# A change to a kernel

A Trainium2 kernel in raw Bass for eight cores. Each change is traced through the code before it is run; then its result is given, and at the end why.

## The inputs

From the reference program:

~~~python
D_MODEL = 1024
BATCH = 1
SEQ = 1024
DEPTH = 1
D_MIX = D_MODEL
CONV_WIDTH = D_MIX // 2
CONV_K = 3
ATTN_HEADS = 8
HEAD_DIM = 64
ATTN_WIDTH = ATTN_HEADS * HEAD_DIM
IDX_HEADS = 8
IDX_DIM = 64
TOPK_MAX = 256
Q_BLOCK = 128
GROUP_DIM = 64
N_GROUPS = D_MIX // GROUP_DIM
NORM_EPS = 1e-6
NEG_INF = -1e30
IN_SPLIT_SIZES = (CONV_WIDTH, CONV_WIDTH, CONV_WIDTH, CONV_WIDTH,
                  ATTN_WIDTH, ATTN_WIDTH, ATTN_WIDTH, ATTN_WIDTH,
                  IDX_HEADS * IDX_DIM, IDX_DIM, IDX_HEADS)
IN_COLS = sum(IN_SPLIT_SIZES)
kernel_name = "hybrid_shortconv_dsa_alibi_adaln"
_drawn_inputs = setup_inputs
def setup_inputs(seed: int = 0) -> dict:
    key = jax.random.key(seed)
    ks = jax.random.split(key, 12)
    f32 = jnp.float32
    x = jax.random.normal(ks[0], (BATCH, SEQ, D_MODEL), f32)
    c = jax.random.normal(ks[1], (BATCH, D_MODEL), f32)
    w_ada = jax.random.normal(ks[2], (DEPTH, D_MODEL, 3 * D_MODEL), f32) * (0.5 * D_MODEL ** -0.5)
    b_ada = jax.random.normal(ks[3], (DEPTH, 3 * D_MODEL), f32) * 0.02
    w_in = jax.random.normal(ks[4], (DEPTH, D_MODEL, IN_COLS), f32) * (D_MODEL ** -0.5)
    conv_w = jax.random.normal(ks[5], (DEPTH, CONV_K, CONV_WIDTH), f32) * (CONV_K ** -0.5)
    conv_b = jax.random.normal(ks[6], (DEPTH, CONV_WIDTH), f32) * 0.02
    idx_k_gain = 1.0 + 0.02 * jax.random.normal(ks[7], (DEPTH, IDX_DIM), f32)
    idx_k_bias = 0.02 * jax.random.normal(ks[8], (DEPTH, IDX_DIM), f32)
    mix_norm_gain = 1.0 + 0.02 * jax.random.normal(ks[9], (DEPTH, D_MIX), f32)
    w_out = jax.random.normal(ks[10], (DEPTH, D_MIX, D_MODEL), f32) * (D_MIX ** -0.5)
    final_gain = 1.0 + 0.02 * jax.random.normal(ks[11], (D_MODEL,), f32)
    return {"x": x, "c": c, "w_ada": w_ada, "b_ada": b_ada, "w_in": w_in,
            "conv_w": conv_w, "conv_b": conv_b, "idx_k_gain": idx_k_gain,
            "idx_k_bias": idx_k_bias, "mix_norm_gain": mix_norm_gain,
            "w_out": w_out, "final_gain": final_gain}
def setup_inputs(seed=0):
    import zlib
    import numpy as np
    out = dict(_drawn_inputs(seed))
    spreads = {}
    factors = {'conv_b': 8.0,
     'idx_k_gain': 4.777,
     'idx_k_bias': 5.523,
     'mix_norm_gain': 8.0,
     'final_gain': 2.824}
    for name, (base, spread) in spreads.items():
        noise = np.random.default_rng([zlib.crc32(name.encode()), seed]).standard_normal(out[name].shape)
        drawn = base * np.exp(spread * noise) if base else spread * noise
        out[name] = __import__('jax').numpy.asarray(drawn.astype(out[name].dtype))
    for name, factor in factors.items():
        out[name] = (out[name] * factor).astype(out[name].dtype)
    return out
~~~

## The kernel

This version passes the check below. Parts that the changes do not touch are left out, as marked.

~~~python
from contextlib import ExitStack
import concourse.bass as bass
from concourse import mybir
CORES = 8
P = 128
S = 1024
DM = 1024
KT = DM // P
NT = S // P
HALF = 512
HD = 64
HEADS = 8
# ... lines 13 to 25 left out
COL = {"cb": 0, "cc": 512, "cx": 1024, "cz": 1536, "q": 2048, "k": 2560, "v": 3072, "az": 3584, "qi": 4096}
# ... lines 27 to 37 left out
STREAM = (["k0", "k1"] + [f"qi{i}" for i in range(4)] + ["k3"]
          + [f"{n}{i}" for n in ("az", "cz", "cb", "q", "g") for i in range(4)]
          + [n for t in range(CT) for n in (f"cc{t}", f"cx{t}")]
          + [f"g{i}" for i in range(4, KT)] + [f"wo{i}" for i in (0, 1, 2, 3, 4, 7)])
APART = ["wo5", "wo6"]
PLACE = {n: i for i, n in enumerate(STREAM + APART)}
SPLIT = {n: i for i, n in enumerate([n for n in STREAM if n[0] not in "gw"] + [f"wo{i}" for i in range(KT)])}
USED = {n: i for i, n in enumerate(["k0", "k1"] + [f"qi{i}" for i in range(4)] + ["k2"] + list(SPLIT)[6:])}
TAKEN = {1: 0, 0: 1, 2: 2, 3: 3}
def build(nc, xt, xo, vecs, w_ki, w_ada, w_v, w_k2, stream, gate_bias, fgain_in, out):
    with ExitStack() as ctx:
# ... lines 49 to 52 left out
        def sem(name):
            return ctx.enter_context(nc.semaphore(name))
# ... lines 55 to 63 left out
        k_raw, k_sq, z_k, ki_s, qi2, qi_raw, _, over_first = region(
            ("k_raw", [P, S], F32), ("k_sq", [P, NT, HD], F32), ("z_k", [P, NT, HD], F32), ("ki_s", [P, S], F32R),
            ("qi2", [P, PAIRS, 2, 2, P], F32R), ("qi_raw", [P, S], F32), ("before_over", [P, S], F32),
            ("over_first", [P, S], BF16))
# ... lines 68 to 87 left out
        over, c_b = region(("over", [P, S], BF16), ("c_b", [P, HALF], F32))
        sb("region_r", [P, S], F32)
        score = sb("score", [P, S], F32)
        (silu_row,) = region(("silu_row", [P, S], F32))
# ... lines 92 to 132 left out
        ps_l = ps("ps_l", [P, 2, S])
# ... lines 134 to 157 left out
        mod_made = sem("mod_made")
# ... lines 159 to 229 left out
        y_high = sem("y_high")
        y_low = sem("y_low")
        out_mm = sem("out_mm")
        out_added = sem("out_added")
        fin_squared = sem("fin_squared")
        fin_base = sem("fin_base")
        fin_root = sem("fin_root")
        gain_done = sem("gain_done")
        out_done = sem("out_done")
# ... lines 239 to 244 stand in the diff
        own_made = sem("own_made")
        own_high = sem("own_high")
        own_low = sem("own_low")
        k_raw_made = sem("k_raw_made")
        k_scaled = sem("k_scaled")
        ki_bias_mm = sem("ki_bias_mm")
        ki_bias = sem("ki_bias")
        shift_high = sem("shift_high")
        shift_low = sem("shift_low")
# ... lines 254 to 279 left out
        def bank_of_k(c):
            return (in_halves(ps_l[:, 1, :]), ps_p[:], ps_m[:], in_halves(ps_l[:, 1, :]))[c]
        def bank_of_score(i):
            return in_halves(ps_l[:, 0, :]) if i % 2 else ps_p[:]
# ... lines 284 to 291 left out
        def bank_of_v(t):
            return ps_m[:, t, :] if t < 2 else ps_l[:, (t - 2) % 4 // 2, cols(t % 2)]
        def doubled(t):
            return t.rearrange("p (g c n) -> p g c n", c=2, n=HD)
        def ki_parts(a):
            return ps_l[:, 0, :].rearrange("p (t a n) -> p t a n", t=NT, a=2)[:, :, a, :]
# ... lines 298 to 305 left out
        def _(sp):
            sp.dma_start(vec[:], vecs).then_inc(vec_in, 16)
            def load_x(kt):
                sp.dma_start(x_in[:, kt, :], xt[:, kt, :]).then_inc(x_loaded[kt], 16)
            def load(name):
                i = PLACE[name]
                if i >= SLOTS:
                    before = STREAM[i - SLOTS]
                    if before in SPLIT:
                        sp.wait_ge(w_used, USED[before] + 1)
                    else:
                        sp.wait_ge(gate_added, int(before[1:]) + 1)
                sp.dma_start(ring_raw[:, i % SLOTS, :], stream[i]).then_inc(w_loaded[i % SLOTS], 16)
            def load_ada(a, kt):
                if a == 1:
                    sp.wait_ge(mod_made, kt + 1)
                sp.dma_start(ada[:, kt, :], w_ada[a, kt]).then_inc(ada_in[kt], 16)
# ... lines 323 to 335 stand in the diff
            for kt in range(KT):
                load_ada(1, kt)
            for i in range(4):
                load(f"qi{i}")
            load("k3")
            for i in range(4):
                sp.wait_ge(mod_made, KT + i + 1)
                sp.dma_start(wv_raw[:, 2 * i:2 * i + 2, :], w_v[:, 2 * i:2 * i + 2, :]).then_inc(v_in[i], 16)
            for name in STREAM[PLACE["k3"] + 1:]:
# ... lines 345 to 347 left out
                if name == "cx2":
# ... lines 349 to 357 left out
                load(name)
# ... lines 359 to 364 left out
        def _(pool):
# ... lines 366 to 384 left out
            def slab_low(name):
                pool.wait_ge(w_high, SPLIT[name] + 1)
                G.tensor_tensor(part(ring_lo, name), part(ring_raw, name), part(ring_hi, name).bitcast(F32),
                                ALU.subtract).then_inc(w_low, 1)
# ... lines 389 to 391 left out
            slab_low("k0")
            G.tensor_tensor(wi_cat[:, :, HEADS:], wki_raw[:, :, HD:KIW], wi_cat[:, :, 0:HEADS].bitcast(F32),
                            ALU.subtract).then_inc(ki_w_low, 1)
            for h in range(HEADS):
                G.memset(head_scale[:, h:h + 1], ATT_SCALE / SLOPE[h])
            for i in range(BITS):
                G.memset(bits[:, i:i + 1], 1 << (BITS - 1 - i))
            G.memset(bits[:, BITS:BITS + 1], 0)
            slab_low("k1")
            link(G.iota(score[:], pattern=[[1, S]], base=0, channel_multiplier=0, allow_small_or_imprecise_dtypes=True))
            pool.wait_ge(vec_in, 16)
# ... lines 403 to 409 stand in the diff
            for i in range(4):
                pool.wait_ge(wv_high, i + 1)
# ... lines 412 to 418 stand in the diff
            pool.wait_ge(v_mm, NT // 2)
# ... lines 420 to 425 stand in the diff
                if k > 0:
                    pool.wait_ge(gate_added, k)
                G.tensor_tensor(gate_part, gate_part, part(ring_raw, f"g{k}", k=2, n=HALF), ALU.add).then_inc(gate_added, 1)
            def conv_product(t):
                pool.wait_ge(conv_copied, t + 1)
                G.tensor_tensor(conv_in[:, t % 2, :, 0, :], conv_in[:, t % 2, :, 0, :], conv_in[:, t % 2, :, 1, :],
                                ALU.add).then_inc(conv_added, 1)
                pool.wait_ge(conv_added, t + 1)
                G.tensor_tensor(u[:, t * CW:(t + 1) * CW], conv_in[:, t % 2, 0, 0, :], conv_in[:, t % 2, 1, 0, :],
                                ALU.mult).then_inc(u_made, 1)
                pool.wait_ge(u_made, t + 1)
                before = u[:, t * CW:t * CW + HALO]
                G.tensor_scalar(before, before, own[:, 1:2], 0.0, ALU.mult, ALU.add).then_inc(u_clear, 1)
            def conv_taps(t):
                pool.wait_ge(u_clear, t + 1)
                pool.wait_ge(conv_first, t + 1)
                for j in range(2):
                    n = 2 * t + j
                    if n > 0:
                        pool.wait_ge(conv_tap, n)
                    tap = V_CW + j * CT + t
                    G.tensor_scalar(tap_out, u[:, t * CW + j:t * CW + j + P], vec[:, tap:tap + 1], 0.0, ALU.mult,
                                    ALU.add).then_inc(conv_scaled, 1)
# ... lines 449 to 461 stand in the diff
                conv_product(t)
                conv_taps(t)
            for i in range(KT):
                slab_low(f"wo{i}")
        @block.scalar
        def _(act):
            A = nc.scalar
            act.wait_ge(vec_in, 16)
            A.activation(silu_c[:, 0, :], vec[:, V_C:V_C + KT], ACT.Tanh, scale=0.5).then_inc(silu_tanh, 1)
            def square(kt):
                act.wait_ge(x_loaded[kt], 16)
                if kt >= 4:
                    act.wait_ge(x_summed, kt - 3)
                A.activation(sq[:, sq_slot(kt), :], x_in[:, kt, :], ACT.Square).then_inc(x_sq, 1)
            def scaled_high(kt):
                act.wait_ge(mod_made, kt + 1)
                A.activation(h_hi[:, kt, :], x_in[:, kt, :], ACT.Copy, scale=mod[:, 0, kt:kt + 1]).then_inc(h_high, 1)
            def slab_high(name):
                act.wait_ge(*loaded(name))
                A.activation(part(ring_hi, name), part(ring_raw, name), ACT.Copy).then_inc(w_high, 1)
            act.wait_ge(const_step, 1)
            A.activation(tiny[:, 0:1], eps[:], ACT.Sqrt)
            square(0)
            act.wait_ge(silu_spread, 1)
            A.activation(in_halves(silu_row[:]), ps_m[:], ACT.Copy).then_inc(silu_saved, 1)
            scaled_high(0)
# ... lines 488 to 502 stand in the diff
            A.activation(root[:, 0, :], ps_m[:, 0, 0:NT], ACT.Sqrt, scale=1.0 / DM, bias=eps[:, 0:1]).then_inc(r_root, 1)
            act.wait_ge(r_spread, 1)
            A.activation(in_halves(r_all[:]), ps_m[:], ACT.Copy).then_inc(r_copied, 1)
            def keys_high(c):
                act.wait_ge(k_scaled, TAKEN[c] + 1)
                for e in range(2):
                    A.activation(key_view(c, e, True), bank_of_k(c)[rows_of(e), :, :], ACT.Copy).then_inc(k_high, 1)
            def own_shifted(kt):
                if kt == 0:
                    act.wait_ge(own_scaled, 1)
                act.wait_ge(mod_made, KT + kt + 1)
                A.activation(h_raw[:, kt, 0, :], h_raw[:, kt, 0, :], ACT.Identity, scale=mod[:, 0, kt:kt + 1],
                             bias=mod[:, 1, kt:kt + 1]).then_inc(own_made, 1)
            def turned_high(dst, src, turned, done):
                for half in range(2):
                    act.wait_ge(turned, half + 1)
                    A.activation(dst[:, 2 * half:2 * half + 2, :, 0, :], two_pairs(src, half), ACT.Copy).then_inc(done, 1)
            def values_weight_high(i):
                act.wait_ge(v_in[i], 16)
# ... lines 522 to 530 stand in the diff
            A.activation(h_own[:, :, 1, :], h_raw[:, :, 0, :], ACT.Copy).then_inc(own_high, 1)
# ... lines 532 to 539 stand in the diff
            slab_high("qi3")
            act.wait_ge(ki_var, 1)
            A.activation(root_k[:, 0, :], kvar[:], ACT.Sqrt, scale=1.0 / HD, bias=eps[:, 0:1]).then_inc(ki_root, 1)
            keys_high(0)
            slab_high("k3")
            values_weight_high(0)
            values_weight_high(1)
            act.wait_ge(ki_turned, 1)
            for half in range(2):
                A.activation(ki_s[0:HD, cols(half)], ps_l[0:HD, 0, cols(half)], ACT.Identity,
                             bias=vec[0:HD, V_KB:V_KB + 1]).then_inc(ki_high, 1)
            act.wait_ge(w_used, USED["qi3"] + 1)
            A.activation(doubled(qi_raw[:]), groups(ps_p[:, 0, :]).unsqueeze(2).to_broadcast([P, HEADS, 2, HD]),
                         ACT.Copy).then_inc(qi_copied, 1)
            values_weight_high(2)
            turned_high(qi2, ps_p, qi_turned, qi_high)
            for i in range(HEADS):
                act.wait_ge(scored, i + 1)
                A.activation(bank_of_score(i), bank_of_score(i), ACT.Relu).then_inc(relu_done, 1)
                if i == 1:
                    values_weight_high(3)
                if i == 3:
                    slab_high("az0")
                if i == 5:
                    slab_high("az1")
            keys_high(2)
            slab_high("az2")
            slab_high("az3")
            def value_high(t):
# ... lines 569 to 571 left out
                A.activation(v_s[:, t, :, 0:HD], groups(bank_of_v(t)), ACT.Copy, scale=root[:, 1, t:t + 1]).then_inc(v_high, 1)
            def gate_tanh(j, last):
                act.wait_ge(w_used, USED[last] + 1)
                A.activation(z_gate[:, j, :], ps_m[:, j, :], ACT.Tanh, scale=0.5).then_inc(z_tanh, 1)
            def gate_slab(k):
                act.wait_ge(*loaded(f"g{k}"))
                A.activation(part(ring_raw, f"g{k}"), part(ring_raw, f"g{k}"), ACT.Copy,
                             scale=silu_c[:, 2, k:k + 1]).then_inc(gate_scaled, 1)
            slab_high("cz0")
# ... lines 581 to 583 left out
            slab_high("cz1")
            slab_high("cz2")
            gate_tanh(0, "az3")
            slab_high("cz3")
            slab_high("cb0")
            value_high(2)
            slab_high("cb1")
            slab_high("cb2")
            gate_tanh(1, "cz3")
            slab_high("cb3")
            slab_high("q0")
            value_high(3)
            slab_high("q1")
            slab_high("q2")
            act.wait_ge(w_used, USED["cb3"] + 1)
# ... lines 599 to 608 stand in the diff
            slab_high("cc1")
            value_high(6)
            act.wait_ge(bv_summed, 1)
            A.activation(b_v2[0:2, :], ps_p[0:2, 0, :], ACT.Copy).then_inc(bv_taken, 1)
            slab_high("cx1")
            slab_high("cc2")
            value_high(7)
            turned_high(q2, ps_m, q_turned, q_high)
            act.wait_ge(bv_spread, 1)
            A.activation(b_v, ps_p[:, 1, :], ACT.Copy).then_inc(bv_copied, 1)
            def softmax_exp(h):
                act.wait_ge(masked, h + 1)
                A.activation(logit[:, h % 2, :], logit[:, h % 2, :], ACT.Exp, scale=-1.0, bias=neg_max[:, h:h + 1],
                             accum_out=w_sum[:, h:h + 1]).then_inc(exp_done, 1)
            def conv_copy(t):
                act.wait_ge(w_used, USED[f"cx{t}"] + 1)
                if t >= 2:
# ... lines 626 to 634 stand in the diff
                    act.wait_ge(p_turned, 2 * h + half + 1)
                    if h >= 2:
                        act.wait_ge(pv_done, h - 1)
                    A.activation(pt[:, h % 2, 0, cols(half)], ps_l[:, 1, cols(half)], ACT.Copy).then_inc(pt_high, 1)
            def mixed_high(n, first, last, bank):
                act.wait_ge(y_turned, n + 1)
                for kt in range(first, last):
                    A.activation(yt_hi[:, kt, :], bank[:, (kt - first) * P:(kt - first + 1) * P], ACT.Copy,
                                 scale=half_gain[:, kt:kt + 1]).then_inc(y_high, 1)
            def attention_root(pr):
                act.wait_ge(var_done, 2 * (pr + 1) + (1 if pr >= 2 else 0))
                for h in (2 * pr, 2 * pr + 1):
                    last = A.activation(rs[:, 0, 1, h:h + 1], var[:, 1, h:h + 1], ACT.Sqrt, scale=1.0 / HD,
                                        bias=tiny[:, h:h + 1])
                last.then_inc(rs_root, 1)
            def conv_started(t):
                act.wait_ge(u_made, t + 1)
                A.activation(conv_t[:, t * P:(t + 1) * P], u[:, t * CW + 2:t * CW + 2 + P], ACT.Identity,
                             scale=vec[:, V_CW + 2 * CT + t:V_CW + 2 * CT + t + 1],
                             bias=vec[:, V_CB + t:V_CB + t + 1]).then_inc(conv_first, 1)
            for h in range(HEADS):
                turned_p_high(h)
                if 1 <= h < HEADS - 1:
# ... lines 658 to 683 stand in the diff
            slab_high("wo7")
            attention_root(3)
            mixed_high(2, CT + 2, CT + 3, ps_l[:, 1, HALF:])
            mixed_high(3, CT + 3, KT, ps_m[:, 0, :])
            for h in range(2):
                act.wait_ge(out_added, h + 1)
                A.activation(fin_sq[:, h, :], result[:, h, :], ACT.Square, accum_out=fin[:, h:h + 1]).then_inc(fin_squared, 1)
            act.wait_ge(fin_base, 1)
            act.wait_ge(fin_squared, 2)
            A.activation(fin[:, 3:4], fin[:, 1:2], ACT.Sqrt, scale=1.0 / DM, bias=fin[:, 2:3]).then_inc(fin_root, 1)
        @block.vector
        def _(dve):
# ... lines 696 to 707 left out
            def modulate(a, kt, silu):
                dve.wait_ge(ada_in[kt], 16 * (a + 1))
                V.tensor_tensor_reduce(ada[:, kt, :], ada[:, kt, :], silu, 1.0,
                                       vec[:, (V_SCALE, V_SHIFT)[a] + kt:(V_SCALE, V_SHIFT)[a] + kt + 1],
                                       ALU.mult, ALU.add, mod[:, a, kt:kt + 1]).then_inc(mod_made, 1)
            def sum_square(kt):
                dve.wait_ge(x_sq, kt + 1)
                if kt > 1:
                    dve.wait_ge(x_summed, kt - 1)
                V.tensor_tensor(sq[:, 0, :], sq[:, 0, :], sq[:, sq_slot(kt), :], ALU.add).then_inc(x_summed, 1)
            def scaled_low(kt):
                dve.wait_ge(h_high, kt + 1)
                V.scalar_tensor_tensor(h_lo[:, kt, :], x_in[:, kt, :], mod[:, 0, kt:kt + 1], h_hi[:, kt, :].bitcast(F32),
                                       ALU.mult, ALU.subtract).then_inc(h_low, 1)
            silu_bank = ps_m[:].rearrange("p a n -> p (a n)")
            dve.wait_ge(silu_saved, 1)
            modulate(0, 0, silu_bank)
            scaled_low(0)
            dve.wait_ge(const_step, 7)
# ... lines 727 to 737 stand in the diff
            def keys_low(c):
                for e in range(2):
                    dve.wait_ge(k_high, 2 * TAKEN[c] + e + 1)
                    V.tensor_tensor(key_view(c, e, False), bank_of_k(c)[rows_of(e), :, :],
                                    key_view(c, e, True).bitcast(F32), ALU.subtract).then_inc(k_low, 1)
            def turned_low(dst, src, high, done):
                for half in range(2):
                    dve.wait_ge(high, half + 1)
# ... lines 746 to 772 stand in the diff
            dve.wait_ge(own_high, 1)
            V.tensor_tensor(h_own[:, :, 0, :], h_raw[:, :, 0, :], h_own[:, :, 1, :].bitcast(F32),
                            ALU.subtract).then_inc(own_low, 1)
            keys_scaled(0)
            dve.wait_ge(ki_sq, 1)
            V.tensor_reduce(kvar[:], k_sq[:], axis=mybir.AxisListType.X, op=ALU.add).then_inc(ki_var, 1)
            dve.wait_ge(ki_root, 1)
            link(V.reciprocal(root_k[:, 1, :], root_k[:, 0, :]))
            V.tensor_tensor(z_k[:], ki_parts(1), root_k[:, 1, :].unsqueeze(2).to_broadcast([P, NT, HD]),
                            ALU.mult).then_inc(ki_z, 1)
            keys_low(0)
# ... lines 784 to 787 left out
            for half in range(2):
                dve.wait_ge(ki_high, half + 1)
                V.scalar_tensor_tensor(ki_s[HD:P, cols(half)], ps_l[0:HD, 0, cols(half)], vec[0:HD, V_KB:V_KB + 1],
                                       ki_s[0:HD, cols(half)].bitcast(F32), ALU.add, ALU.subtract).then_inc(ki_low, 1)
            turned_low(qi2, ps_p, qi_high, qi_low)
            dve.wait_ge(wi_taken, 1)
            dve.wait_ge(const_done, 1)
            dve.wait_ge(qi_low, 2)
            for i in range(HEADS):
                dve.wait_ge(relu_done, i + 1)
                if i > 0:
# ... lines 799 to 804 stand in the diff
                V.scalar_tensor_tensor(v_s[:, t, :, HD:P], groups(bank_of_v(t)), root[:, 1, t:t + 1],
                                       v_s[:, t, :, 0:HD].bitcast(F32), ALU.mult, ALU.subtract).then_inc(v_low, 1)
            def gate_z(j):
                dve.wait_ge(z_tanh, j + 1)
                V.scalar_tensor_tensor(z_gate[:, j, :], z_gate[:, j, :], 1.0, ps_m[:, j, :], ALU.add,
                                       ALU.mult).then_inc(z_done, 1)
            def queries_scaled():
                dve.wait_ge(w_used, USED["q3"] + 1)
                for half in range(2):
                    four = slice(4 * half, 4 * half + 4)
                    V.tensor_tensor(doubled(q_raw[:, half, :]),
                                    groups(ps_p[:, 1, :])[:, four, :].unsqueeze(2).to_broadcast([P, 4, 2, HD]),
                                    head_scale[:, four].unsqueeze(2).unsqueeze(3).to_broadcast([P, 4, 2, HD]),
                                    ALU.mult).then_inc(q_scaled, 1)
            def gate_sum(k):
                dve.wait_ge(*loaded(f"g{k}"))
                dve.wait_ge(gate_added, k)
                V.scalar_tensor_tensor(gate_part, part(ring_raw, f"g{k}", k=2, n=HALF), silu_c[:, 2, k:k + 1], gate_part,
# ... lines 823 to 829 stand in the diff
                link(V.tensor_scalar(miss[:], cnt[:, 0:1], float(TOPK), lost, ALU.is_lt, ALU.mult))
                link(V.tensor_scalar(cand[:], cand[:], miss[:, 0:1], bits[:, i:i + 1], ALU.bitwise_xor, ALU.bitwise_xor))
# ... lines 832 to 840 stand in the diff
                    step(*of)
            dve.wait_ge(dist_made, 1)
            link(V.tensor_scalar(level[:], cand[:, 0:1].bitcast(F32), NEG / 2, None, ALU.max))
            link(V.tensor_scalar(rank, score2, level[:, 0:1], 0.0, ALU.is_gt, ALU.add, accum_out=cnt[:, 0:1]))
            link(V.tensor_scalar(cnt[:, 1:2], cnt[:, 0:1], -1.0, float(TOPK), ALU.mult, ALU.add))
            link(V.tensor_scalar(equal, score2, level[:, 0:1], None, ALU.is_equal))
            link(V.tensor_tensor_scan(rank[:, 0], equal[:, 0], equal[:, 0], 0.0, ALU.add, ALU.max))
            link(V.tensor_tensor_scan(rank[:, 1], equal[:, 1], equal[:, 1], rank[:, 0, HALF - 1:], ALU.add, ALU.max))
            value_low(6)
# ... lines 850 to 866 left out
            def mask(h):
# ... lines 868 to 870 left out
                V.tensor_tensor_reduce(logit[:, h % 2, :], ps_l[:, 0, :], score[:], -SLOPE[h], 3e38, ALU.add, ALU.min,
                                       neg_max[:, h:h + 1]).then_inc(masked, 1)
            def turned_p_low(h):
                for half in range(2):
                    dve.wait_ge(pt_high, 2 * h + half + 1)
                    V.tensor_tensor(pt[:, h % 2, 1, cols(half)], ps_l[:, 1, cols(half)],
# ... lines 877 to 902 left out
                    V.scalar_tensor_tensor(y_a[:, at], o_raw[:, at], rs[:, 1, 1, h:h + 1], z_gate[:, 0, at], ALU.mult,
                                           ALU.mult).then_inc(y_made, 1)
            def mixed_low(first, last, bank):
                dve.wait_ge(y_high, last)
                for kt in range(first, last):
                    V.scalar_tensor_tensor(yt_lo[:, kt, :], bank[:, (kt - first) * P:(kt - first + 1) * P],
                                           half_gain[:, kt:kt + 1], yt_hi[:, kt, :].bitcast(F32), ALU.mult,
                                           ALU.subtract).then_inc(y_low, 1)
            value_low(7)
# ... lines 912 to 932 stand in the diff
                    conv_norm()
            normalise(0)
            normalise(1)
            normalise(2)
            mixed_low(0, CT, ps_p[:, 0, :])
            sum_out(3)
            mixed_low(CT, CT + 2, ps_l[:, 1, 0:HALF])
            mixed_low(CT + 2, CT + 3, ps_l[:, 1, HALF:])
            normalise(3)
# ... lines 942 to 959 left out
        def _(pe):
# ... lines 961 to 973 left out
            def index_key(kt):
# ... lines 975 to 977 left out
                for half in range(2):
                    dst = ps_l[:, 0, cols(half)]
# ... lines 980 to 992 left out
            for kt in range(KT):
# ... lines 994 to 999 left out
                    pe.wait_ge(r_inverse, 1)
                    for t in range(NT):
                        last = T.matmul(ps_m[:, t // 4, t % 4 * P:(t % 4 + 1) * P],
                                        root[:, 1, t:t + 1].to_broadcast([P, P]), ident[:], start=True, stop=True)
                    last.then_inc(r_spread, 1)
                if kt == 1:
                    first_keys(1, 0)
                if kt >= 1:
                    first_keys(1, kt)
# ... lines 1009 to 1014 stand in the diff
            def keys_half(c, half, first=0, last=KT):
                for kt in range(first, last):
                    ins = keys(c, kt, half)
                if half == 1 and last == KT:
                    ins.then_inc(w_used, 1)
            def project_slab(group, i, dst):
                name = f"{group}{i}"
                pe.wait_ge(w_low, SPLIT[name] + 1)
                hi, lo = (part(r, name, k=2, n=HALF) for r in (ring_hi, ring_lo))
# ... lines 1024 to 1029 left out
            def project(group, dst):
                for i in range(4):
                    project_slab(group, i, dst)
# ... lines 1033 to 1044 left out
            pe.wait_ge(mod_made, 2 * KT)
            pe.wait_ge(k_raw_made, 1)
            for kt in range(KT):
                last = T.matmul(ps_l[0:HD, 0, 0:1], wki_raw[:, kt, 0:HD], mod[:, 1, kt:kt + 1], start=(kt == 0),
# ... lines 1049 to 1052 left out
            for t in range(NT):
                last = T.matmul(ps_l[:, 0, t * P:(t + 1) * P], k_raw[:, t * P:(t + 1) * P],
# ... lines 1055 to 1062 left out
            for t in range(NT):
                last = T.transpose(ps_l[0:HD, 0, t * P:(t + 1) * P], z_k[:, t, :], ident[:])
# ... lines 1065 to 1111 left out
            project("az", ps_m[:, 0, :])
            value_passes(2)
            pe.wait_ge(v_low, 2)
            project("cz", ps_m[:, 1, :])
            value_passes(3)
            pe.wait_ge(rel_added, HEADS)
            project("cb", ps_p[:, 0, :])
# ... lines 1119 to 1135 left out
            def logits(h):
# ... lines 1137 to 1142 left out
                for half in range(2):
                    dst = ps_l[:, 0, cols(half)]
# ... lines 1145 to 1147 left out
            def conv_slab(t, a):
                name = (f"cc{t}", f"cx{t}")[a]
                if t == 0:
                    pe.wait_ge(bv_copied, 1)
                else:
                    pe.wait_ge(conv_copied, t)
                pe.wait_ge(w_low, SPLIT[name] + 1)
                hi, lo = (part(r, name, k=KT, n=P) for r in (ring_hi, ring_lo))
                dst = ps_p[:, a, 0:2 * CW]
                for kt in range(KT):
                    T.matmul(dst, hi[:, kt, :], h_own[:, kt].rearrange("p a n -> p (a n)"), start=(kt == 0), stop=False)
# ... lines 1159 to 1166 stand in the diff
                for half in range(2):
                    if h >= 1:
                        pe.wait_ge(pt_low, 2 * h - 1 + half)
                    turn(ps_l[:, 1, cols(half)], logit[:, h % 2, cols(half)]).then_inc(p_turned, 1)
            def weigh(h):
                pr, e = h // 2, h % 2
                if e == 0:
                    if pr == 0:
                        pe.wait_ge(q_low, 2)
# ... lines 1176 to 1190 left out
                    dst = ps_p[:, half, :]
                    T.matmul(dst, yt_hi[:, kt, :], hi[:, half, :], start=(kt == 0), stop=False)
                    T.matmul(dst, yt_hi[:, kt, :], lo[:, half, :], start=False, stop=False)
                    last = T.matmul(dst, yt_lo[:, kt, :], hi[:, half, :], start=False, stop=(kt == KT - 1))
                    if kt == KT - 1:
                        last.then_inc(out_mm, 1)
                if kt < KT - 1 and halves[-1] == 1:
                    last.then_inc(w_used, 1)
            for h in range(HEADS):
# ... lines 1200 to 1218 stand in the diff
                if h == 7:
                    pe.wait_ge(y_made, 1)
                    turn(ps_p[:, 0, :], y_c).then_inc(y_turned, 1)
            weigh(HEADS - 1)
            pe.wait_ge(y_made, 1 + 4)
            turn(ps_l[:, 1, 0:HALF], y_a, 2).then_inc(y_turned, 1)
            project_out(0)
            project_out(1)
            pe.wait_ge(y_made, 1 + 6)
            turn(ps_l[:, 1, HALF:], y_a[:, 2 * P:], 1).then_inc(y_turned, 1)
# ... lines 1229 to 1237 left out
def kernel(x, c, w_ada, b_ada, w_in, conv_w, conv_b, idx_k_gain, idx_k_bias, mix_norm_gain, w_out, final_gain):
# ... lines 1239 to 1248 left out
    for name in STREAM + APART:
        group, i = name.rstrip("0123456789"), int(name[-1])
        if group == "wo":
            slab = wo[i * P:(i + 1) * P]
        elif group == "g":
            slab = wa[:, i, 2 * DM:3 * DM]
        elif group in ("k", "cc", "cx"):
            slab = w[:, :, COL[group] + i * P:COL[group] + (i + 1) * P]
        else:
            slab = w[:, 2 * i:2 * i + 2, COL[group]:COL[group] + HALF]
# ... lines 1259 to 1289 left out
~~~

## The check

Each version is built for the chip and then run in the instruction-level simulator with its race detector on. The run must end, and the outputs must be finite and agree with the reference within bounds. A version can fail by a data race, a semaphore race, a deadlock, NaN or inf, wrong values, a read of memory that it has not written, or a refusal by the build. The simulator fills memory that was never written with NaN and refuses most reads of bytes that still belong to an earlier tile. The race detector takes semaphore waits and drains, with what follows from them, as order. Queue order serves between TensorE's matmuls and transposes, except in the row-tile case below; on another engine it does not order a compute instruction's write after an earlier compute instruction's read, whatever the distance. It also counts as data races, when nothing orders them, two engines on one PSUM bank and 32-partition quadrant, reads included; two matmuls from different row tiles of one tiling mode into one bank and quadrant; and two Pool instructions in which different Q7 cores both read or both write the same 16 partitions, the cores being counted from each operand's start partition. A wait on an engine's compute instruction covers its earlier compute instructions. Most reads of SBUF or PSUM bytes last written under another tensor's name are refused, padding included.

## Change 1, to the kernel above

~~~diff
--- before.py
+++ after.py
@@ -239,6 +239,7 @@
         silu_saved = sem("silu_saved")
         own_scaled = sem("own_scaled")
         k2_high = sem("k2_high")
+        silu_moved = sem("silu_moved")
         k2_low = sem("k2_low")
         apart_in = [sem("apart_in0"), sem("apart_in1")]
         u_clear = sem("u_clear")
@@ -323,13 +324,11 @@
             load_x(0)
             load_ada(0, 0)
             sp.dma_start(wki_raw[:].rearrange("p k n -> p (k n)"), w_ki).then_inc(ki_in, 16)
+            load("k0")
             load_x(1)
             load_ada(0, 1)
-            load("k0")
-            load_x(2)
-            load_ada(0, 2)
             load("k1")
-            for kt in range(3, KT):
+            for kt in range(2, KT):
                 load_x(kt)
                 load_ada(0, kt)
             sp.dma_start(k2_raw[:], w_k2).then_inc(k2_in, 16)
@@ -403,7 +402,7 @@
             link(G.tensor_scalar(score[:], score[:], own[:, 0:1], NEG, ALU.is_lt, ALU.mult))
             G.affine_select(out=score[:, OWN:S], in_=score[:, OWN:S], compare_op=ALU.is_ge, fill=NEG, base=0,
                             pattern=[[-1, P]], channel_multiplier=1).then_inc(const_done, 1)
-            pool.wait_ge(mod_made, 2 * KT)
+            pool.wait_ge(mod_made, KT + 4)
             for i in range(4):
                 slab_low(f"qi{i}")
             slab_low("k3")
@@ -412,7 +411,7 @@
                 two = slice(2 * i, 2 * i + 2)
                 G.tensor_tensor(wv_lo[:, two, :], wv_raw[:, two, :], wv_hi[:, two, :].bitcast(F32),
                                 ALU.subtract).then_inc(wv_low, 1)
-            for group in ("az", "cz", "cb", "q"):
+            for group in ("az", "cz", "cb"):
                 for i in range(4):
                     slab_low(f"{group}{i}")
             pool.wait_ge(w_used, USED["k3"] + 1)
@@ -420,6 +419,8 @@
             G.memset(gate_part, 0.0).then_inc(gate_cleared, 1)
             G.iota(neg_dist, pattern=[[HALF, 2], [1, HALF]], base=-OWN, channel_multiplier=-1,
                    allow_small_or_imprecise_dtypes=True).then_inc(dist_made, 1)
+            for i in range(4):
+                slab_low(f"q{i}")
             pool.wait_ge(bias_in, 16)
             for k in range(KT // 2):
                 pool.wait_ge(gate_scaled, k + 1)
@@ -449,13 +450,15 @@
                     pool.wait_ge(conv_scaled, n + 1)
                     dst = conv_t[:, t * P:(t + 1) * P]
                     G.tensor_tensor(dst, dst, tap_out, ALU.add).then_inc(conv_tap, 1)
+            for name in ("cc0", "cx0", "cc1", "cx1"):
+                slab_low(name)
             pool.wait_ge(selected, 1)
-            for name in ("cc0", "cx0", "cc1", "cx1", "cc2", "cx2"):
-                slab_low(name)
             conv_product(0)
+            slab_low("cc2")
+            conv_product(1)
+            slab_low("cx2")
+            conv_taps(0)
             slab_low("cc3")
-            conv_taps(0)
-            conv_product(1)
             slab_low("cx3")
             conv_taps(1)
             for t in range(2, CT):
@@ -488,15 +491,16 @@
             act.wait_ge(ki_in, 16)
             A.activation(wki_cat[:, :, 0:HD], wki_raw[:, :, 0:HD], ACT.Copy).then_inc(ki_w_high, 1)
             A.activation(wi_cat[:, :, 0:HEADS], wki_raw[:, :, HD:KIW], ACT.Copy).then_inc(ki_w_high, 1)
+            slab_high("k0")
             square(1)
             scaled_high(1)
-            slab_high("k0")
-            square(2)
-            scaled_high(2)
             slab_high("k1")
-            for kt in range(3, KT):
+            for kt in range(2, KT):
                 square(kt)
-                scaled_high(kt)
+                if kt < 6:
+                    scaled_high(kt)
+            scaled_high(6)
+            scaled_high(7)
             act.wait_ge(k2_in, 16)
             A.activation(k2_hi[:], k2_raw[:], ACT.Copy).then_inc(k2_high, 1)
             act.wait_ge(x_mm, 1)
@@ -522,9 +526,16 @@
                 act.wait_ge(mod_made, KT + 4 + i + 1)
                 two = slice(2 * i, 2 * i + 2)
                 A.activation(wv_hi[:, two, :], wv_raw[:, two, :], ACT.Copy).then_inc(wv_high, 1)
-            for kt in range(6):
+            for kt in range(3):
                 own_shifted(kt)
+            act.wait_ge(k_raw_made, 1)
+            A.activation(ps_l[:, 0, :], silu_row[:], ACT.Copy).then_inc(silu_moved, 1)
+            own_shifted(3)
+            slab_high("qi0")
             keys_high(1)
+            slab_high("qi1")
+            own_shifted(4)
+            own_shifted(5)
             own_shifted(6)
             own_shifted(7)
             act.wait_ge(own_made, KT)
@@ -532,8 +543,6 @@
             A.activation(shift2[:, :, 0], mod[:, 1, :], ACT.Copy).then_inc(shift_high, 1)
             act.wait_ge(ki_bias, 1)
             A.activation(k_raw[0:HD, :], k_raw[0:HD, :], ACT.Identity, bias=b_ki[0:HD, 0:1]).then_inc(ki_copied, 1)
-            slab_high("qi0")
-            slab_high("qi1")
             slab_high("qi2")
             act.wait_ge(ki_tok, 1)
             A.activation(k_sq[:], ki_parts(0), ACT.Square).then_inc(ki_sq, 1)
@@ -599,10 +608,8 @@
             A.activation(c_b[:], ps_p[:, 0, :], ACT.Copy).then_inc(cb_copied, 1)
             slab_high("q3")
             value_high(4)
-            gate_slab(0)
-            gate_slab(1)
-            gate_slab(2)
-            gate_slab(3)
+            for k in range(KT // 2):
+                gate_slab(k)
             slab_high("cc0")
             value_high(5)
             slab_high("cx0")
@@ -626,9 +633,10 @@
                     act.wait_ge(u_made, t - 1)
                 src = ps_p[:, :, 0:2 * CW]
                 A.activation(conv_in[:, t % 2].rearrange("p a c n -> p a (c n)"), src, ACT.Copy).then_inc(conv_copied, 1)
-            softmax_exp(0)
             conv_copy(0)
             slab_high("cx2")
+            softmax_exp(0)
+            conv_copy(1)
             softmax_exp(1)
             def turned_p_high(h):
                 for half in range(2):
@@ -658,26 +666,26 @@
                     softmax_exp(h + 1)
                 if h == 0:
                     slab_high("cc3")
-                if h == 1:
                     slab_high("cx3")
-                if h < 3:
-                    conv_copy(h + 1)
+                if h < 2:
+                    conv_copy(h + 2)
                 if h < CT:
                     conv_started(h)
-                if h == 4:
+                if h == 3:
                     slab_high("wo0")
                     slab_high("wo1")
-                if h == 5:
+                if h == 4:
                     slab_high("wo2")
                     slab_high("wo3")
+                if h == 5:
+                    slab_high("wo4")
+                    slab_high("wo5")
                 if h == 6:
                     act.wait_ge(var_done, 1 + 4)
                     A.activation(rs[:, 0, 0, :], var[:, 0, :], ACT.Sqrt, scale=1.0 / HD, bias=eps[:, 0:1]).then_inc(rs_root, 1)
                     attention_root(0)
                     attention_root(1)
-            slab_high("wo4")
-            slab_high("wo5")
-            slab_high("wo6")
+                    slab_high("wo6")
             attention_root(2)
             mixed_high(0, 0, CT, ps_p[:, 0, :])
             mixed_high(1, CT, CT + 2, ps_l[:, 1, 0:HALF])
@@ -727,11 +735,14 @@
             V.tensor_scalar(centre_gain[:], centre_gain[:], vec[:, V_KG:V_KG + 1], None, ALU.mult).then_inc(centre_scaled, 1)
             for kt in range(1, KT):
                 modulate(0, kt, silu_bank if kt < 6 else silu_row[:])
-                sum_square(kt)
+                if kt < KT - 1:
+                    sum_square(kt)
                 scaled_low(kt)
-                if kt == 1:
+                if kt == 3:
                     dve.wait_ge(centre_turned, 1)
                     V.tensor_scalar(centre[:, 1, :], ps_p[:, 1, 0:HD], 1.0, None, ALU.mult).then_inc(centre_done, 1)
+                if kt == KT - 2:
+                    sum_square(KT - 1)
             def keys_scaled(c):
                 dve.wait_ge(w_used, USED[f"k{c}"] + 1)
                 V.tensor_tensor(bank_of_k(c), bank_of_k(c), in_halves(r_all[:]), ALU.mult).then_inc(k_scaled, 1)
@@ -746,27 +757,26 @@
                     two = slice(2 * half, 2 * half + 2)
                     V.tensor_tensor(dst[:, two, :, 1, :], two_pairs(src, half), dst[:, two, :, 0, :].bitcast(F32),
                                     ALU.subtract).then_inc(done, 1)
-            def shift(kt):
-                modulate(1, kt, silu_row[:])
+            def shift(kt, silu=silu_row[:]):
+                modulate(1, kt, silu)
             shift(0)
             shift(1)
             dve.wait_ge(r_root, 1)
             V.reciprocal(root[:, 1, :], root[:, 0, :]).then_inc(r_inverse, 1)
-            shift(2)
-            shift(3)
             dve.wait_ge(k2_high, 1)
             V.tensor_tensor(k2_lo[:], k2_raw[:], k2_hi[:].bitcast(F32), ALU.subtract).then_inc(k2_low, 1)
-            shift(4)
+            shift(2)
             dve.wait_ge(r_copied, 1)
             V.tensor_tensor(h_raw[:, :, 0, :], x_in[:, :, OWN - HALO:S],
                             r_all[:, OWN - HALO:S].unsqueeze(1).to_broadcast([P, KT, CW]), ALU.mult).then_inc(own_scaled, 1)
-            shift(5)
-            keys_scaled(1)
-            shift(6)
             dve.wait_ge(ki_mm, 1)
             dve.wait_ge(own_scaled, 1)
             V.tensor_tensor(k_raw[:], ps_l[:, 0, :], r_all[:], ALU.mult).then_inc(k_raw_made, 1)
-            shift(7)
+            shift(3)
+            keys_scaled(1)
+            dve.wait_ge(silu_moved, 1)
+            for kt in range(4, KT):
+                shift(kt, ps_l[:, 0, :])
             keys_low(1)
             dve.wait_ge(ki_bias_mm, 1)
             V.tensor_scalar(b_ki[0:HD, :], ps_l[0:HD, 0, 0:1], 1.0, None, ALU.mult).then_inc(ki_bias, 1)
@@ -799,6 +809,8 @@
                     dve.wait_ge(rel_added, i)
                 V.scalar_tensor_tensor(in_halves(score[:]), bank_of_score(i), w_idx[:, i:i + 1], in_halves(score[:]),
                                        ALU.mult, ALU.add).then_inc(rel_added, 1)
+                if i == 5:
+                    keys_scaled(2)
             dve.wait_ge(rel_added, HEADS)
             def value_low(t):
                 dve.wait_ge(v_high, t + 1)
@@ -823,7 +835,7 @@
                                        ALU.mult, ALU.add).then_inc(gate_added, 1)
             link(V.memset(cand[:], 0))
             def bisect(i):
-                junk = over_first if i <= 3 else over
+                junk = over_first if i <= 2 else over
                 link(V.tensor_scalar(junk[:], score[:], cand[:, 0:1].bitcast(F32), 0.0, ALU.is_ge, ALU.add,
                                      accum_out=cnt[:, 0:1]))
                 lost = -1.0 if i == 0 else float(1 << (BITS - i))
@@ -832,9 +844,9 @@
             def shift_parted():
                 dve.wait_ge(shift_high, 1)
                 V.tensor_tensor(shift2[:, :, 1], mod[:, 1, :], shift2[:, :, 0].bitcast(F32), ALU.subtract).then_inc(shift_low, 1)
-            between = {0: [(keys_scaled, 2)], 1: [(keys_low, 2)], 2: [(keys_scaled, 3)], 3: [(keys_low, 3)], 4: [(value_low, 0)],
-                       5: [(value_low, 1)], 7: [(shift_parted,)], 9: [(gate_z, 0)], 11: [(value_low, 2)], 13: [(gate_z, 1)],
-                       16: [(value_low, 3)], 22: [(value_low, 4)], 24: [(queries_scaled,)], 27: [(value_low, 5)]}
+            between = {0: [(keys_low, 2)], 1: [(keys_scaled, 3)], 2: [(keys_low, 3)], 3: [(value_low, 0)], 5: [(value_low, 1)],
+                       7: [(shift_parted,)], 8: [(gate_z, 0)], 10: [(value_low, 2)], 13: [(gate_z, 1)], 15: [(value_low, 3)],
+                       21: [(value_low, 4)], 23: [(queries_scaled,)], 26: [(value_low, 5)]}
             for i in range(BITS + 1):
                 bisect(i)
                 for step, *of in between.get(i, []):
@@ -912,21 +924,22 @@
             turned_low(q2, ps_m, q_high, q_low)
             mask(0)
             mask(1)
+            gate_sum(4)
             for h in range(HEADS):
                 turned_p_low(h)
                 if h + 2 < HEADS:
                     mask(h + 2)
-                if h in (1, 2):
-                    gate_sum(h + 3)
-                if h == 3:
+                if h == 0:
+                    gate_sum(5)
+                if h == 1:
                     gate_sum(6)
                     gate_sum(7)
                 if h in (2, 4):
                     sum_out(h // 2 - 1)
-                if h == 4:
+                if h == 3:
                     dve.wait_ge(gate_spread, 1)
                     V.tensor_scalar(gate_all, ps_p[:], 1.0, None, ALU.mult).then_inc(gate_copied, 1)
-                if h == 5:
+                if h == 4:
                     conv_gate()
                 if h == 6:
                     sum_out(2)
@@ -1009,6 +1022,7 @@
                 if kt == 6:
                     pe.wait_ge(x_summed, KT - 1)
                     pe.wait_ge(mod_made, 6)
+                    pe.wait_ge(silu_saved, 1)
                     for t in range(NT):
                         last = T.matmul(ps_m[:, 0, t:t + 1], sq[:, 0, t * P:(t + 1) * P], ones[:, 0:1], start=True, stop=True)
                     last.then_inc(x_mm, 1)
@@ -1159,8 +1173,10 @@
                     last = T.matmul(dst[:, 0:CW], lo[:, kt, :], h_own[:, kt, 1, :], start=False, stop=(kt == KT - 1))
                 last.then_inc(w_used, 1)
             conv_slab(0, 0)
+            conv_slab(0, 1)
+            conv_slab(1, 0)
             logits(0)
-            conv_slab(0, 1)
+            conv_slab(1, 1)
             logits(1)
             def turn_p(h):
                 pe.wait_ge(exp_done, h + 1)
@@ -1200,19 +1216,19 @@
                 turn_p(h)
                 if h + 2 < HEADS:
                     logits(h + 2)
-                if h < 3:
-                    conv_slab(h + 1, 0)
-                    conv_slab(h + 1, 1)
+                if h < 2:
+                    conv_slab(h + 2, 0)
+                    conv_slab(h + 2, 1)
                 if h >= 1:
                     weigh(h - 1)
-                if h == 4:
+                if h == 2:
                     pe.wait_ge(conv_copied, CT)
                     pe.wait_ge(gate_added, KT)
                     for half in range(2):
                         last = T.matmul(ps_p[:, half, :], ones[:, 0:1].to_broadcast([P, P]), gate_part[:, half, :],
                                         start=True, stop=True)
                     last.then_inc(gate_spread, 1)
-                if h == 5:
+                if h == 4:
                     pe.wait_ge(gate_copied, 1)
                     pe.wait_ge(conv_tap, 2 * CT)
                     turn(ps_p[:, 1, :], conv_t).then_inc(conv_turned, 1)
~~~

### Trace

1. The hunks in order.
   - New semaphore `silu_moved`.
   - SP issues `load("k0")` and `load("k1")` earlier.
   - Pool's wait on `mod_made` falls from 16 to 12; the q slabs move after `dist_made`; `cc0..cx1` move before `selected`; conv pieces are reordered.
   - ACT: `k0` before `square(1)`, `scaled_high(6)` and `(7)` after the squares, a copy of `silu_row` into `ps_l[:, 0, :]`, earlier qi slabs, earlier conv copies and `wo` slabs.
   - DVE: `sum_square(7)` advanced, centre copy at kt 3, shifts reordered with 4..7 reading `ps_l[:, 0, :]`, `keys_scaled(2)` inside the score loop, `over` from i = 3, new `between`, gate sums and gate copy earlier.
   - PE: extra `silu_saved` wait, conv slabs one step earlier, gate spread at h = 2, conv turn at h = 4.

2. Front loop, kt = 6 and 7. ACT runs `square(6)` (x_summed 3), `square(7)` (x_summed 4), then `scaled_high(6)` (mod_made 7). DVE at kt = 6 does `modulate(0,6)`, `sum_square(6)`, `scaled_low(6)` (h_high 7), `sum_square(7)`. Nothing ACT waits for lies behind h_high 7. `x_summed` still rises in kt order, so PE's wait for 7 means all eight squares are summed.

3. PE then writes `ps_m[:, 0, 0:8]`. The DVE readers `modulate(0,0..5)` are covered by mod_made 6; ACT's read into `silu_row` is covered by the added `pe.wait_ge(silu_saved, 1)`.

4. Can the centre copy at kt = 3 meet `first_keys(1, ...)` in `ps_p[:, 1]`? The body of `first_keys` and PE's centre waits are left out. DVE's iterations 1..3 take no other printed wait on PE, so a PE wait for `centre_done` merely lasts longer. In the old code the copy followed `scaled_low(1)`, so an h_low 2 wait at kt = 1 would not have covered it then. No printed line makes a conflict.

5. The new PSUM buffer. PE's ki result in `ps_l[:, 0, :]` is read by `V.tensor_tensor(k_raw[:], ps_l[:, 0, :], ...)`, incrementing `k_raw_made`. ACT waits for that, writes all 1024 fp32 per partition, and increments `silu_moved`. DVE waits for it before `shift(4, ps_l[:, 0, :])`. The next printed PE write there, at `ps_l[0:HD, 0, 0:1]`, follows `pe.wait_ge(mod_made, 2 * KT)`, after all four reads. Each use has an order. The write is fp32, and each modulate takes one PSUM tensor input beside SBUF `ada`, which the Trainium skill's PSUM page permits; `silu_bank` was the same form.

6. Is there a cycle there? ACT needs `own_scaled`, mod_made 11 (`shift(2)`) and then `k_raw_made`; all three precede `silu_moved` in DVE's list. DVE also passes `keys_scaled(1)` first, needing w_used 2 from PE. PE's printed wait for mod_made 16 stands after its key section (partly left out). ACT's `own_shifted(3)` needs mod_made 12, before DVE's new wait. `keys_high(1)` needs k_scaled 1, also before it. `own_shifted(4..7)` then follow DVE's 13..16. It runs on.

7. Pool's wait of 12. `shift(3)` is after `own_scaled` and `k_raw_made`, so 12 covers those reads. Before writing, each `slab_low("qi*")` waits for w_high, and ACT's qi0 comes after its `silu_row` read. Each wv_lo piece waits for `wv_high`, which itself waits for mod_made 13..16. Overlays in the omitted allocations cannot be checked further.

8. `keys_scaled(2)` at i = 5 wants w_used 7. DVE has by then issued rel_added 6. Two score banks alternate, so head 6 needs head 4 consumed and head 7 needs head 5 consumed; both are available while DVE waits. It touches `ps_m`, not a score bank. PE's placement of k2 is omitted; `USED` puts it directly after qi3. k_scaled still counts c = 1, 0, 2, 3, matching `TAKEN`.

9. `over` at i = 3: if it lies on bytes read by `keys_scaled(3)`, is queue order relied upon? `keys_low(3)` now runs after i = 2 and waits for k_high 7 and 8, which ACT raises only after k_scaled 4. That wait orders the read before the later write. The old version had the same spacing one step later.

10. Slab counts. ACT and Pool both still go k0, k1, qi, k3, az, cz, cb, q, cc/cx, wo, so `SPLIT[name] + 1` remains right. Pool's q slabs now wait on v_mm 4; PE's printed az, cz and value passes precede q and Pool has already parted az, cz and cb.

11. Conv entry. PE: slabs (0,0), (0,1), (1,0), logits 0, (1,1), logits 1. `conv_slab(1,0)` waits conv_copied 1, which ACT gives before `softmax_exp(0)`. ACT then parts cx2, does exp 0, then `conv_copy(1)` after w_used cx1, which PE reaches without exp 1. Hidden SP lines at `cx2` could matter; none is printed that waits on exp 0.

12. Loop h = 0: PE slab 2 waits conv_copied 2, already made. Pool does product 0, cc2, product 1 (conv_copied 2), cx2, and only then `conv_taps(0)`, which needs `conv_started(0)`. ACT's `conv_copy(2)` needs cx2 used and u_made 1, both ahead of those taps. At h = 1 slab 3 needs cc3, parted after taps 0; ACT's `conv_started(0)` at h = 0 has released them. Products 0 and 1 occupy different `t % 2` buffers and separate `u` ranges.

13. Gate sums. STREAM places are cc2 = 31, cx2 = 32, cc3 = 33, g4 = 35 and g7 = 38. `SLOTS` is omitted, but ACT parts cc2 before `bv_copied`, on which cc0 depends, so four slots would already have hung. With five, g4, g5, g6, g7 await cx1, cc2, cx2, cc3. DVE issues mask 1, mask 2 and mask 3 before the respective sums, so PE's logits 2 and 3 and its slabs continue; more slots ask for earlier slabs.

14. Gate spread at PE h = 2: conv_copied 4 is given in ACT's h = 1 and gate_added 8 in DVE's h = 1. `ps_p` is thus read out. DVE copies at h = 3; PE at h = 4 waits gate_copied and conv_tap 8, the latter released by `conv_started(3)` in ACT's h = 3. DVE's `conv_gate()` follows `sum_out(1)` at h = 4, so var_done still takes its conv step fifth, as `1 + 4` expects. The bytes behind `gate_all` are declared in omitted lines; an overlay freed between h = 2 and h = 4 would be a race no printed line shows.

15. `wo` slabs. ACT's `conv_copy(3)` in h = 1 waits for cx3 used, so wo writes from h = 3 follow every conv matmul. Previously wo0..wo6 were also parted before `mixed_high(0)`, hence before any `project_out`; that coexistence is unchanged.

16. Weighing: no printed fault follows. The riskiest new access is the silu copy in `ps_l[:, 0, :]`, closed by `dve.wait_ge(silu_moved, 1)` and `pe.wait_ge(mod_made, 2 * KT)`. Residual doubt lies in omitted overlays (a race) and SP waits (a deadlock). The forecast is a pass.

Verdict before the run: it passes the check (chance of passing: 77 in 100).

### Result

The version passed the check. It also gave the right result on a Trainium2 chip.

## Why change 1 passed

A near version deadlocked:

~~~text
DeadlockException: Deadlock detected!
simulate(): machine quiescent with 39 timeline(s) still parked — deadlock:
  core 0 I-1239: parked on SemWait { wait: SyncWait { sync_type: semaphore, id: 208, ant_name: Some("pt_high"), wait_mode: sem_ge_imm, wait_value: Some(5), wait_reg: None }, receive_overhead_ns: 7 }
  core 0 I-174: parked on SemWait { wait: SyncWait { sync_type: semaphore, id: 151, ant_name: Some("w_used"), wait_mode: sem_ge_imm, wait_value: Some(32), wait_reg: None }, receive_overhead_ns: 0 }
[cut]
~~~

From that version to this one:

~~~diff
--- before.py
+++ after.py
@@ -460,6 +460,6 @@
             conv_taps(0)
             slab_low("cc3")
+            slab_low("cx3")
             conv_taps(1)
-            slab_low("cx3")
             for t in range(2, CT):
                 conv_product(t)
~~~

The order that the near version breaks is among Pool's conv pieces. After change 1 ACT runs `conv_copy(h + 2)` before `conv_started(h)`, so at h = 1 the copy of slab 3 stands ahead of `conv_started(1)`. That copy waits for `USED["cx3"] + 1`, which is 32. PE gives it only after `SPLIT["cx3"] + 1` of `w_low`, Pool's `slab_low("cx3")`. Pool's `conv_taps(1)` waits for `conv_first` 2, which `conv_started(1)` gives. The line `slab_low("cx3")`, printed before `conv_taps(1)`, keeps this open.

The near version has the two lines the other way round, which closes a ring: Pool waits for ACT, ACT for PE, PE for Pool. Its message fits. `w_used` 32 is the count for `cx3`; the parked instruction is ACT's `conv_copy(3)` or SP's reload of the slot that held `cx3`, which waits for the same value; the low number I-174 would suit SP, whose block is written first, if instructions are numbered as written. Either way the count for `cx3` never came. `pt_high` 5 is likely DVE's `turned_p_low(2)`, as ACT never leaves h = 1.

The deciding rule, from the code: a queue's wait holds its later instructions. In the older ACT order `conv_started(1)` followed `conv_copy(2)`, so `cx3` was not needed there.

The trace in hindsight. The forecast was right, but not every risk was closed. Step 12 decided the conv loop; it closed `conv_taps(0)` and said "slab 3 needs cc3", without naming `cx3`, whose parting must precede `conv_taps(1)`. Step 16 chose the silu copy as riskiest; the near run shows that the conv order was at least as tight.

Recounted, the `STREAM` places, `k_scaled` order, `x_summed` 7 and `mod_made` 12 hold. Steps 4, 6, 7, 8, 11, 13 and 14 leaned partly on left-out lines: `first_keys`, PE's key section, the overlays, the score matmuls, SP's `cx2` lines, `SLOTS`, and where `var_done` rises.

The pass settles the doubts about overlays and SP waits for the simulator; the chip run gave the right result.

To carry over. When conv copies on one engine are moved ahead of the step that releases another engine's taps, recheck every slab those copies depend on: its parting must come before the taps on the waiting engine's queue.
